# A change to a kernel

A Trainium2 kernel in raw Bass. Each change is traced through the code before it is run; then its result is given, and at the end why.

## The inputs

From the reference program:

~~~python
D_MODEL = 1024
BATCH = 1
SEQ = 1024
DEPTH = 1
PLE_DIM = 256
D_CONF = D_MODEL // 2
D_SC = D_MODEL // 2
N_GROUPS_CONF = 8
N_GROUPS_SC = 8
CONF_KERNEL = 31
SC_KERNEL = 3
FFN_KERNEL = 3
D_FF = 2816
EPS = 1e-6
W_IN_COLS = 2 * D_CONF + 3 * D_SC + 2 * D_MODEL
GRID_W = 64
CTX_LEN = 256
D_MIX = D_MODEL
D_ATTN = D_MIX // 2
D_POOL = D_MIX - D_ATTN
MLA_HEADS = 4
QK_NOPE_DIM = 128
QK_ROPE_DIM = 64
QK_HEAD_DIM = QK_NOPE_DIM + QK_ROPE_DIM
V_HEAD_DIM = D_ATTN // MLA_HEADS
Q_LORA_RANK = 256
KV_LORA_RANK = 128
ROPE_AXIS_DIM = QK_ROPE_DIM // 2
ROPE_BASE = 10000.0
POOL_WINDOWS = (2, 4, 8, 16)
POOL_GROUPS = len(POOL_WINDOWS)
POOL_GROUP_DIM = D_POOL // POOL_GROUPS
Q_BLOCK = 128
NORM_EPS = 1e-6
OFF_CQ = 0
OFF_CKV = OFF_CQ + Q_LORA_RANK
OFF_KR = OFF_CKV + KV_LORA_RANK
OFF_GA = OFF_KR + QK_ROPE_DIM
OFF_PIN = OFF_GA + D_ATTN
OFF_GP = OFF_PIN + D_POOL
D_IN_PROJ = OFF_GP + D_POOL
_drawn_inputs = setup_inputs
def setup_inputs(seed=0):
    out = dict(first_inputs(seed))
    for name, value in second_inputs(seed + 1).items():
        if name != "x":
            out[name + "_2"] = value
    return out
def setup_inputs(seed=0):
    import zlib
    import numpy as np
    out = dict(_drawn_inputs(seed))
    spreads = {}
    factors = {'b_gate': 8.0,
     'conv_a_b': 4.79,
     'ln_a_g': 3.21,
     'ln_a_b': 8.0,
     'conv_f_b': 6.214,
     'g_ple': 7.987,
     'ctx_2': 8.0,
     'c_ctx_2': 8.0,
     'b_mod_2': 5.488,
     'norm_g_2': 3.107,
     'q_lora_g_2': 8.0,
     'w_uq_2': 4.478,
     'kv_lora_g_2': 8.0,
     'q_norm_g_2': 8.0,
     'k_norm_g_2': 8.0,
     'pool_scale_2': 4.412}
    for name, (base, spread) in spreads.items():
        noise = np.random.default_rng([zlib.crc32(name.encode()), seed]).standard_normal(out[name].shape)
        drawn = base * np.exp(spread * noise) if base else spread * noise
        out[name] = __import__('jax').numpy.asarray(drawn.astype(out[name].dtype))
    for name, factor in factors.items():
        out[name] = (out[name] * factor).astype(out[name].dtype)
    return out
~~~

## The kernel

This version passes the check below. Parts that the changes do not touch are left out, as marked.

~~~python
import concourse.bass as bass
from concourse import mybir
from contextlib import ExitStack
F32 = mybir.dt.float32
F32R = mybir.dt.float32r
ALU = mybir.AluOpType
ACT = mybir.ActivationFunctionType
AX = mybir.AxisListType
P = 128
S = 1024
D = 1024
KD = D // P
H = 512
# ... lines 14 to 16 left out
DFF = 2816
NF = DFF // P
NDC = 6
PAIRS = NF - 2
# ... lines 21 to 23 left out
NKEY = S + CTX
KT = NKEY // P
HEADS, NOPE, ROPE, VD = 4, 128, 64, 128
QH = NOPE + ROPE
# ... lines 28 to 33 left out
ROWS = [
    [("conv_a_w", 124), ("conv_a_b", 4)],
    [("b_gate", 16), ("ln_a_g", 4), ("ln_a_b", 4), ("conv_b_w", 12), ("g_ffn", 8), ("conv_f_b", 22),
     ("g_ple", 8), ("g_final", 8), ("norm_g_2", 8), ("b_mod_2", 24), ("q_lora_g_2", 2),
# ... lines 38 to 40 left out
COL = {}
for _b, _bin in enumerate(ROWS):
    _at = _b * P
    for _name, _n in _bin:
        COL[_name] = _at
# ... lines 46 to 75 left out
def ds(i, n=1):
    return bass.ds(i, n)
def build_program(nc, A, out, ydram, fdram):
# ... lines 79 to 103 left out
    ones = at("ones", [P, P], F32, o_c + 512)
    tab = at("tab", [P, 3 * P], F32, o_c + 1024)
    small = at("small", [P, 128], F32, o_c + 2560)
    cs = at("silu_c", [P, KD, 2], F32, o_c + 3072)
    mod_sb = at("mod_sb", [P, 24, 2], F32, o_c + 3200)
    rotm = at("rotm", [ROPE, ROPE], F32, o_c + 3392)
# ... lines 110 to 144 left out
    cosb = at("cosb", [ROPE, S], F32, o_xah)
    sinb = at("sinb", [ROPE, S], F32, o_xah + KB4)
# ... lines 147 to 152 left out
    krot = at("k_rot", [ROPE, NKEY], F32, o_r + 27648)
    ckvT = at("ckv_t", [P, NKEY], F32, o_t)
    krT = at("kr_t", [ROPE, NKEY], F32, o_t + 5120)
    sqkr = at("sq_kr", [ROPE, NKEY], F32, o_t + 10240)
# ... lines 157 to 172 left out
    sqk = at("sq_head", [P, NKEY], F32, o_xbh + 53248)
    qwork = at("q_rope_work", [P, S], F32, o_xbh + 58368)
# ... lines 175 to 182 left out
    PS = nc.alloc_psum_tensor("ps", [P, 4096], F32)
    ST, SC, MODB = 2048, 3584, 3072
    sems = {}
    def sem(name):
        if name not in sems:
            sems[name] = nc.alloc_semaphore(name)
        return sems[name]
# ... lines 190 to 195 left out
    def col(name, k, p=P):
        return tab[0:p, COL[name] + k:COL[name] + k + 1]
    def dcol(name, k):
        return tab[:, ds(k + COL[name])]
    def tile(x, k, a=0, b=1024):
        if isinstance(k, int):
            return x[:, k, a:b]
        return x[:, ds(k), a:b].rearrange("p o n -> p (o n)")
# ... lines 204 to 214 left out
    def wsum_part(r):
        return wsum[:, r, H:S]
    def comb_source(u, n):
        return raw_part(u, {0: 0, 1: 1, 6: 3}[n]) if n in (0, 1, 6) else wsum_part({2: 1, 3: 2, 4: 0, 5: 3}[n])
    def comb_source_ready(engine, q, u, n):
        if n == 0:
            engine.wait_ge(sem(f"st_raw{u % 2}"), q * 128 + 64 * (u // 2 + 1))
        elif n in (2, 3, 5):
            engine.wait_ge(sem("st_sum"), q * 16 + (4 * u + {2: 2, 3: 3, 5: 4}[n]))
# ... lines 224 to 229 stand in the diff
        return slice(H * (n % 2), H * (n % 2 + 1)), n // 2
    def free(job):
        return pair_free[job.slot], job.half() + 1
    def settle(engine):
        engine.wait_ge(sem("consts_in"), 48)
    def sync_program(sp):
        def load(slab, dst_cols, src, first=False):
            if not first:
                sp.wait_ge(split_done, slab.val(-1))
            sp.dma_start(dst_cols, src).then_inc(raw_in[slab.slot], 16)
        def slab8(slab, w, c, first=False):
            load(slab, raw[:, slab.slot, :].rearrange("p (k n) -> p k n", n=P),
                 w[:, ds(c, P)].rearrange("(k p) n -> p k n", p=P), first)
        def slabk(slab, w, kts, c, n=P, r0=0):
            load(slab, raw[:, slab.slot, 0:kts * n].rearrange("p (k n) -> p k n", n=n),
                 w[ds(r0, kts * P), ds(c, n)].rearrange("(k p) n -> p k n", p=P))
        w_in, w_up, w_down = A["w_in"][0], A["w_up"][0], A["w_down"][0]
        L = Lin(SLABS["glu"])
        def x_rows(t, n, arrived):
            sp.dma_start(xn[:, t:t + n, :], A["x"][0, t * P:(t + n) * P, :].rearrange("(t p) f -> p t f", p=P)).then_inc(sem(arrived), 16)
        x_rows(0, 1, "load_in0")
        sp.dma_start(gbc[:, :], A["g_mix"][0:1, :].to_broadcast([P, D])).then_inc(sem("consts_in"), 16)
# ... lines 252 to 268 left out
        def x_columns(u, m):
            to = xcols[u][:, m, :] if isinstance(m, int) else xcols[u][:, ds(m), :].rearrange("p o n -> p (o n)")
            sp.dma_start(to.rearrange("p (t f) -> p t f", f=P),
                         A["x"][0, :, ds(m * P + u * 4 * P, P)].rearrange("(t p) f -> p t f", p=P)).then_inc(sem(f"load_in{u}"), 16)
        for name, c, w2, a, b, off in (("mix_b", 3584, A["w_b_out"][0], 0, 3, 5), ("mix_b", 3584, A["w_b_out"][0], 3, 8, -3),
                                       ("mix_a", 2560, A["w_a_out"][0], 0, 2, 0), ("mix_a", 2560, A["w_a_out"][0], 2, 6, 0),
                                       ("mix_a", 2560, A["w_a_out"][0], 6, 8, 0)):
# ... lines 276 to 284 left out
        with sp.Fori(0, KD // 2) as q:
            for u in range(2):
                slab8(Lin(SLABS["wo"] + u, 2, q), A["w_o"][0], q * (2 * P) + u * P)
# ... lines 288 to 290 left out
        def comb_raw(i, u, tile_col):
            for r in range(4):
                sp.dma_start(raw_part(u, r).rearrange("p (k n) -> p k n", n=P),
                             w_up[H * (r % 2):H * (r % 2 + 1), ds(tile_col + DFF * (r // 2), P)].rearrange("(k p) n -> p k n", p=P)
                             ).then_inc(sem(f"st_raw{u % 2}"), 16)
        def f_store(src, t):
            sp.wait_ge(sem("f_ready"), t + 1)
            to = fdram[t] if isinstance(t, int) else fdram[ds(t, 1)].rearrange("o p n -> (o p) n")
            sp.dma_start(to, src[:, 0:S]).then_inc(sem("f_out"), 16)
# ... lines 300 to 316 left out
        with sp.Fori(0, (PAIRS - 2) // 2) as q:
# ... lines 318 to 321 left out
        sp.wait_ge(sem("st_split"), 7 * (PAIRS - 1))
        down_slab(0, 0)
        down_slab(0, 1)
        f_store(T[1], NF - 2)
        sp.wait_ge(sem("f_out"), 16 * (NF - 1))
        sp.wait_ge(sem("st_done"), 4 + 7 * PAIRS - 3)
        f_load(0)
        sp.wait_ge(sem("st_done"), 4 + 7 * PAIRS)
        sp.dma_start(cstage[:, :, :], A["ctx_2"][0].rearrange("(t p) f -> p t f", p=P)).then_inc(sem("ctx_p_in"), 16)
        sp.dma_start(pstage[:, :, :], A["p"][0, 0].rearrange("(t p) f -> p t f", p=P)).then_inc(sem("ctx_p_in"), 16)
# ... lines 332 to 341 stand in the diff
                    sp.wait_ge(sem("f_out"), 16 * NF)
                f_load({7: 3, 11: 4, 19: 5}[n])
        for u in range(2):
            slabk(Lin(SLABS["w_ple"] + u), A["w_ple"][0], 2, u * H, H)
        with sp.Fori(0, KD // 2) as q:
            for u in range(2):
                slab8(Lin(SLABS["ple"] + u, 2, q), A["w_ple_gate"][0], q * (2 * P) + u * P)
        w2 = A["w_in_2"][0]
        L = Lin(SLABS["mla_in"])
# ... lines 351 to 353 left out
        sp.dma_start(cosb[:, :], A["rope_cos"]).then_inc(sem("rope_in"), 16)
        sp.dma_start(sinb[:, :], A["rope_sin"]).then_inc(sem("rope_in"), 16)
# ... lines 356 to 366 left out
        for u in range(2):
            slab = Lin(SLABS["w_pool"] + u)
            load(slab, raw[:, slab.slot, 0:2 * P].rearrange("p (g n) -> p g n", n=P),
                 A["w_pool_2"][0, 2 * u:2 * u + 2].rearrange("g p n -> p g n"))
        for n, gq in enumerate(GROUPS):
            slab8(Lin(SLABS["pool"] + n), w2, OFF_GP + gq * P)
        w_kv, w_q = A["w_ukv_2"][0], A["w_uq_2"][0]
# ... lines 374 to 392 left out
        sp.dma_start(csq[:, :], A["rope_q"]).then_inc(sem("rope_in"), 16)
# ... lines 394 to 396 left out
        slab8(L, A["w_out_2"][0], 0)
        slab8(L + 1, A["w_out_2"][0], P)
# ... lines 399 to 402 left out
        for m in range(2, 8):
            slab8(L + m, A["w_out_2"][0], m * P)
# ... lines 405 to 410 left out
    def pool_program(pool, n_slabs):
        def split(slab, first=False, lag=0, hi=None, lo=None, n=1024):
# ... lines 413 to 420 left out
            nc.gpsimd.tensor_tensor(small[:, 106 + slab.slot:107 + slab.slot], ones[:, 0:1], ones[:, 0:1], ALU.mult)
# ... lines 422 to 441 left out
        for begin, end, lag in ((2, SLABS["ffn"] + 4, 0), (SLABS["ple"], SLABS["w_pool"], 0),
                                (SLABS["pool"], SLABS["heads"], 0),
                                (SLABS["out"] + 2, n_slabs, 0)):
            if begin == SLABS["ple"]:
                comb_token_lo(0)
                comb_token_lo(1)
                with pool.Fori(0, PAIRS // 4) as q:
# ... lines 449 to 452 left out
                pool.wait_ge(sem("st_done"), 4 + 7 * PAIRS - 2)
                split(L)
                f_low(0)
                pool.wait_ge(sem("st_done"), 4 + 7 * PAIRS)
# ... lines 457 to 462 left out
                for u in range(2):
                    cols = slice(u * H, u * H + H)
# ... lines 465 to 469 left out
            if begin == SLABS["out"] + 2:
# ... lines 471 to 477 left out
                for h in range(HEADS):
                    for t in range(8):
                        pool.wait_ge(sem("rs"), 8 * h + t + 1)
# ... lines 481 to 489 left out
    def tensor_program(pe):
        mm = nc.tensor.matmul
        def split_products(dst, whk, wlk, rhk, rlk, first, last, begun=None):
            n = len(dst)
            done = None
            for w, r, f, l in ((whk, rhk, True, False), (whk, rlk, False, False), (wlk, rhk, False, True)):
                for j in range(n):
                    ins = mm(dst[j], w, r[j], start=first and f, stop=last and l)
# ... lines 498 to 502 left out
        def gemm(job, slab, rh, rl, kts, wcol, new_slab=True, n=1024, each_k=None, waited=KD, order=None,
# ... lines 504 to 510 left out
            for n_k, k in enumerate(order):
# ... lines 512 to 515 left out
                if weights is None:
                    w = slice(wcol(k), wcol(k) + P)
# ... lines 518 to 526 left out
        def warm(n, bank=6):
            for _ in range(n):
                mm(PS[:, H * bank:H * (bank + 1)].rearrange("p (t n) -> p t n", n=P), ones[:, :],
                   ident[:, :].unsqueeze(1).to_broadcast([P, 4, P]), start=True, stop=True)
# ... lines 531 to 538 left out
        def column_sums(src, n, at_col, ready, count):
            pe.wait_ge(ready, count)
            for t in range(n):
                last = mm(PS[:, SC + at_col + t:SC + at_col + t + 1], src[:, t * P:(t + 1) * P],
                          ones[:, 0:1], start=True, stop=True)
            last.then_inc(sem("cols_pe"), 1)
        def broadcast(dg, n, count):
            pe.wait_ge(sem("diag"), count)
            d = dg.rearrange("p t n -> p (t n)")
            for a in range(0, n * P, H):
                b = min(a + H, n * P)
                last = mm(PS[:, ST + a:ST + b], ones[:, :], d[:, a:b], start=True, stop=True)
# ... lines 551 to 558 left out
        def glu_half(u, c, ks):
            J, L = Lin(JOBS["glu"] + u), Lin(SLABS["glu"] + u)
            q = slice(H * c, H * (c + 1))
# ... lines 562 to 607 left out
        for a in (0, H):
            last = mm(PS[:, ST + a:ST + a + H], ones[:, :], T[1][:, a:a + H], start=True, stop=True)
# ... lines 610 to 635 left out
            per = 8 // kts
            for m in range(KD):
                if sums is not None and m >= 3:
                    sums(m - 3)
                if between is not None:
                    between(m)
                gemm(J + m, L + m // per, hi, lo, kts, lambda k: k * (P * per) + (m % per) * P, new_slab=m % per == 0,
                     begins=begins if m == 0 else 1, each_k=(sem("f_lo"), 4 * c - 2) if m == 0 else None)
        def mod_columns(g, macs):
# ... lines 645 to 651 stand in the diff
        J, L = Lin(JOBS["ffn"]), Lin(SLABS["ffn"])
        def up_sums(n):
            if n == 6:
                column_sums(rbc, 8, 0, sem("ss_done"), 9)
        def up_scale(n):
            if n == 4:
                broadcast(T[3][:, 0:1024].rearrange("p (t n) -> p t n", n=P), 8, 2)
        gemm(J, L, XBh, XBl, KD, w8, each_k=(sem("fx_lo"), 0), between=up_sums)
        gemm(J + 1, L + 1, XBh, XBl, KD, w8, between=up_scale)
        for k in range(2, 4):
            gemm(J + k, L + k, XBh, XBl, KD, w8)
        def combination(q, u, n):
# ... lines 664 to 673 left out
            else:
                pe.wait_ge(sem("st_read"), q * 40 + (10 * u + (1, 3, 4, 6, 7, 9)[n - 1]))
# ... lines 676 to 681 left out
            for k in range(4):
                w = slice(cols.start + k * P, cols.start + (k + 1) * P)
                for i, (wp, bp) in enumerate(((whi, bh), (whi, bl), (wlo, bh))):
                    last = mm(o, wp[:, s, w], bp[:, k, :], start=k == 0 and i == 0, stop=k == 3 and i == 2)
            last.then_inc(sem("st_done"), 1)
        pe.wait_ge(pair_free[0], (Lin(JOBS["ffn"]) + 4).half())
        with pe.Fori(0, PAIRS // 4) as q:
# ... lines 689 to 696 left out
        pe.wait_ge(sem("st_copied"), PAIRS + 1)
        pe.wait_ge(sem("st_read"), 10 * PAIRS + 4)
        for k in range(4):
# ... lines 700 to 703 left out
            for m in range(2):
                w = slice(k * 2 * P + m * P, k * 2 * P + m * P + P)
# ... lines 706 to 712 left out
        for t in range(2):
            pe.wait_ge(sem("cs_ready"), t + 1)
            transposes(Lin(JOBS["ctx"] + t), [cstage[:, t, k * P:(k + 1) * P] for k in range(KD)])
        for k in range(2):
            pe.wait_ge(sem("ctx_p_in"), 32)
            transposes(Lin(JOBS["p"] + k), [pstage[:, t, k * P:(k + 1) * P] for t in range(8)])
        def columns_due(c):
            def hook(m):
                of = 8 * c + m - 3
# ... lines 722 to 728 stand in the diff
        def square_sums(m):
            pe.wait_ge(sem("fx_sq"), 9 + m)
            for t in range(8):
                last = mm(PS[:, SC + 128 + 8 * m + t:SC + 129 + 8 * m + t], T[1 + 2 * (m % 2)][:, t * P:(t + 1) * P],
                          ones[:, 0:1], start=True, stop=True)
            last.then_inc(sem("cols_pe") if m == KD - 1 else sem("ss_done"), 1)
        def end_sums(n):
            if n in (2, 4):
                square_sums(n // 2 + 5)
        ffn_down(NDC - 1, 3, square_sums)
        def p_product(J, m):
            gemm(J, None, XAh[:, 4:6, :], XAl[:, 4:6, :], 2, lambda k: (k, slice(m * P, m * P + P)), new_slab=False,
# ... lines 741 to 749 left out
        def part_sums(src, at_col, final=False):
            for t in range(8):
                last = mm(PS[:, SC + at_col + t:SC + at_col + t + 1], src[:, t * P:(t + 1) * P], ones[:, 0:1], start=True, stop=True)
# ... lines 753 to 768 left out
        def key_tile(u, k):
            if u == 0:
                pe.wait_ge(sem("h_lo"), k + 2)
            j, w = J + 2 + u, slice(k * P, (k + 1) * P)
# ... lines 773 to 789 left out
        def key_sums(n):
            if n == 4:
                pe.wait_ge(sem("lora_sq"), 4)
                for t in range(KT):
                    mm(PS[:, SC + 32 + t:SC + 33 + t], sqkr[:, t * P:(t + 1) * P], ones[0:ROPE, 0:1], start=True, stop=True)
# ... lines 795 to 808 left out
        for a in (0, H):
            last = mm(PS[0:ROPE, ST + a:ST + a + H], rotm[:, :], krT[:, a:a + H], start=True, stop=True)
# ... lines 811 to 817 left out
        for n, gq in enumerate(GROUPS):
            gemm(J + 2 * n, L + n, XBh, XBl, KD, w8)
            pe.wait_ge(sem("branch2_lo"), n + 1)
            gemm(J + (2 * n + 1), None, XAh[:, 4 + gq:5 + gq, :], XAl[:, 4 + gq:5 + gq, :], 1,
                 lambda k: (gq, slice(0, P)), new_slab=False, weights=(wpoolh, wpooll))
        def three(out, wh, wl, rh, rl, first=True, final=True):
            f = mm(out, wh, rh, start=first, stop=False)
            mm(out, wh, rl, start=False, stop=False)
            return f, mm(out, wl, rh, start=False, stop=final)
        def key_product(h, c):
            w = slice(0, NOPE)
            slot = Lin(SLABS["heads"] + h).slot
            k = slice(H * c, min(H * (c + 1), NKEY))
            first, last = three(PS[:, k], whi[:, slot, w], wlo[:, slot, w], CKh[:, k], CKl[:, k])
            if c == 0:
                first.then_inc(slab_begun, 1)
            return last
# ... lines 835 to 843 stand in the diff
            k0, k1 = ((0, 4), (4, 8), (8, 10))[j]
            if j == 2:
                pe.wait_ge(sem("kbc_read"), 3 * h + 1)
            for k in range(k0, k1):
                o = H * (5 + j % 2) + (k - k0) * P
                last = mm(PS[:, o:o + P], rcp[:, k:k + 1].to_broadcast([P, P]), ident[:, :], start=True, stop=True)
            last.then_inc(sem("kbc"), 1)
        def query_product(h, c, col, at_bank, sums=None):
            slot = Lin(SLABS["heads"] + h).slot
            q = slice(H * c, H * (c + 1))
            for k in range(2):
                w = slice(NOPE + 2 * P * k + col, NOPE + 2 * P * k + col + P)
                o = PS[:, H * (at_bank + c):H * (at_bank + c + 1)]
                mm(o, whi[:, slot, w], CQh[:, k, q], start=k == 0, stop=False)
                if sums is not None:
                    key_sum(sums + 2 * k)
                mm(o, whi[:, slot, w], CQl[:, k, q], start=False, stop=False)
                if sums is not None:
                    key_sum(sums + 2 * k + 1)
                last = mm(o, wlo[:, slot, w], CQh[:, k, q], start=False, stop=k == 1)
# ... lines 864 to 877 left out
        def scores(g, a, k0, k1, sums=None):
            q = slice(P * (2 * (g % 4) + a), P * (2 * (g % 4) + a + 1))
            o = PS[:, NKEY * a + k0:NKEY * a + k1]
            k = slice(k0, k1)
            mm(o, QNh[:, q], KNh[:, k], start=True, stop=False)
            if sums is not None:
                query_sum(sums)
            mm(o, QNh[:, q], KNl[:, k], start=False, stop=False)
            if sums is not None:
                query_sum(sums + 1)
            mm(o, QNl[:, q], KNh[:, k], start=False, stop=False)
            if sums is not None:
                query_sum(sums + 2)
            mm(o, QRs[:, q], KRs[:, k], start=False, stop=False)
            if sums is not None:
                query_sum(sums + 3)
            return mm(o, QRs[:, q], KRl[:, k], start=False, stop=True)
        def pv(g):
# ... lines 896 to 899 left out
            o = PS[:, SC:SC + 2 * P]
            v = slice(VD * (h % 2), VD * (h % 2 + 1))
            for k in range(KT):
                if k % 4 == 0:
                    pe.wait_ge(sem("pt_lo"), 6 * g + 4 + k // 4)
                mm(o, Vh[:, k, v], PTh[:, k, :], start=k == 0, stop=False)
                mm(o, Vh[:, k, v], PTl[:, k, :], start=False, stop=False)
                last = mm(o, Vl[:, k, v], PTh[:, k, :], start=False, stop=k == KT - 1)
# ... lines 908 to 911 left out
        for h in range(HEADS):
# ... lines 913 to 945 left out
            if h % 2 == 0:
                pe.wait_ge(sem("kn_lo"), 3 * h + 3)
                pe.wait_ge(sem("qr_f"), h + 1)
                wv = slice(5 * P, 7 * P)
                for i in range(KT // 2):
                    for k in (2 * i, 2 * i + 1):
                        keys = slice(k * P, (k + 1) * P)
                        o = PS[:, H * (2 + i) + 2 * P * (k % 2):H * (2 + i) + 2 * P * (k % 2 + 1)]
                        mm(o, CKh[:, keys], whi[:, L.slot, wv], start=True, stop=False)
                        mm(o, CKh[:, keys], wlo[:, L.slot, wv], start=False, stop=False)
                        last = mm(o, CKl[:, keys], whi[:, L.slot, wv], start=False, stop=True)
# ... lines 957 to 963 left out
            if h % 2 == 0:
                pe.wait_ge(sem("v_lo"), 5 * (h // 2) + 3)
            scores(g, 0, 1024, 1280)
            scores(g, 1, 0, 256)
            pe.wait_ge(sem("k_rcp"), h + 1)
            if h % 2 == 0:
                pe.wait_ge(sem("v_lo"), 5 * (h // 2 + 1))
            if h:
# ... lines 972 to 981 stand in the diff
            for g in range(4 * h + 1, 4 * h + 4):
                pe.wait_ge(sem("s_read"), 2 * g - 1)
                scores(g, 0, 0, 512)
                if g > 4 * h + 1:
                    turn(g - 1, 0)
                scores(g, 0, 512, 1024)
                if g == 4 * h + 1:
                    turn(g - 1, 0)
                turn(g - 1, 1)
# ... lines 991 to 1025 left out
                last.then_inc(sem("yt_pe"), 1)
    def one(f):
        return f[0], 1
    cqs = at("sq_cq", [P, 2, S], F32, o_xah + 4 * KB4)
    var, sd, rcp = small[:, 0:16], small[:, 16:32], small[:, 32:48]
    ssq, c_ss = small[:, 48:56], small[:, 56:58]
    Gx, Gc, gfn = small[:, 64:72], small[:, 72:80], small[:, 80:88]
    rql, rqs = small[:, 88:96], small[:, 96:104]
    eps_col = small[:, 64:65]
# ... lines 1035 to 1041 stand in the diff
        def root(n, count):
            act.wait_ge(sem("var"), count)
            fn(sd[:, 0:n], var[:, 0:n], ACT.Sqrt).then_inc(sem("sd"), 1)
        act.dma_start(ident[:, :], A["ident"]).then_inc(sem("consts_in"), 16)
        act.dma_start(rotm[:, :], A["rotate"]).then_inc(sem("consts_in"), 16)
        act.wait_ge(sem("consts_set"), 2)
        fn(sd[:, 12:13], ones[:, 0:1], ACT.Sqrt)
        def x_square(t):
            act.wait_ge(*((sem("load_in0"), 16), (sem("load_in1"), 16), (sem("xn_in2"), 16), (sem("load_in0"), 32), (sem("load_in1"), 32))[t if t < 2 else t // 2 + 1])
# ... lines 1051 to 1066 left out
        for b, bin_ in enumerate(ROWS):
            r = 0
            for name, n in bin_:
                src = A[name]
                if name in ("q_norm_g_2", "k_norm_g_2"):
                    act.dma_start(rows[r:r + 1, b, :], src[0:1, 0:P]).then_inc(sem("rows_in"), 16)
                    act.dma_start(rows[r + 1:r + 2, b, 0:ROPE], src[0:1, P:QH]).then_inc(sem("rows_in"), 16)
                    if name == "q_norm_g_2":
                        for u in range(2):
                            act.dma_start(rows[r + 1:r + 2, b, ROPE:P].rearrange("r (a u j) -> r a u j", u=2, j=16)[:, :, u, :],
# ... lines 1077 to 1094 left out
        for k, name in enumerate(("c_2", "c_ctx_2")):
            fn(cs[:, :, k], tab[:, COL[name]:COL[name] + KD], ACT.Silu).then_inc(sem("cs"), 1)
# ... lines 1097 to 1107 left out
        def gate_sigmoid(name, a, b, c0):
            with act.Fori(a, b) as m:
# ... lines 1110 to 1112 left out
                fn(T[0][:, 0:S], pair(J), ACT.Sigmoid, bias=dcol("b_gate", m + c0)).then_inc(*one(free(J)))
# ... lines 1114 to 1125 left out
        for i in range(4):
            act.wait_ge(sem("ln_n"), i + 1)
            fn(conv[:, i, :], conv[:, i, :], ACT.Silu, scale=col("ln_a_g", i), bias=col("ln_a_b", i)).then_inc(sem("a_silu"), 1)
# ... lines 1129 to 1149 left out
        def token_combs(ks):
            act.wait_ge(job_done, JOBS["ffn"])
            for k in ks:
                for to, u in ((2, 0), (1, 1)) if k < 4 else ((3, 0), (0, 1)):
                    fn(tcf[:, to, k % 4, :], R[:, k, H * u:H * (u + 1)], ACT.Copy, scale=col("g_ffn", k)).then_inc(sem("tc_act"), 1)
# ... lines 1155 to 1188 left out
        def comb_out(q, u, final=False):
# ... lines 1190 to 1192 left out
            act.wait_ge(sem("st_read"), q * 40 + (10 * u + 9))
# ... lines 1194 to 1203 left out
            act.wait_ge(sem("st_read"), q * 40 + (10 + 10 * u + 8))
            act.wait_ge(sem("f_out"), t * 16)
            fn(T[1][:, 0:S], T[0][:, 0:S], ACT.Identity, scale=dcol("conv_f_w", t), bias=dcol("conv_f_b", t)).then_inc(sem("fc_tap"), 1)
            if not final:
                weight_hi(q, g + 10)
        with act.Fori(0, PAIRS // 4 - 1) as q:
            for u in range(4):
                comb_out(q, u)
        for u in range(4):
# ... lines 1213 to 1236 stand in the diff
                    act.wait_ge(sem("ctx_p_in"), 32)
                    if t == 0:
                        act.wait_ge(sem("st_read"), 10 * PAIRS + 10)
                    else:
                        act.wait_ge(sem("c_sq"), 1)
                    fn(rbc[:, :], cstage[:, t, :], ACT.Square, accum_out=c_ss[:, t:t + 1]).then_inc(sem("c_sq"), 1)
# ... lines 1243 to 1249 stand in the diff
                    fn(ctxT[:, :, t * P:(t + 1) * P], pair(J).rearrange("p (m n) -> p m n", n=P), ACT.Copy).then_inc(*one(free(J)))
                for k in range(2):
                    J = Lin(JOBS["p"] + k)
                    act.wait_ge(job_done, J.val(1))
                    fn(XAh[:, 4 + k, :], pair(J), ACT.Copy).then_inc(sem("pt_hi"), 1)
        for m in range(KD):
            act.wait_ge(*free(Lin(JOBS["ffn_end"] + m)))
            fn(XBh[:, m, :], R[:, m, :], ACT.Copy, scale=col("g_ple", m)).then_inc(sem("fx_hi"), 1)
            act.wait_ge(sem("mod_pe"), MODG)
# ... lines 1259 to 1265 left out
        for m in range(8):
            fn(ctxT[:, m, :], ctxT[:, m, :], ACT.Identity, scale=Gc[:, m:m + 1], bias=mod_sb[:, m, 1:2]).then_inc(sem("hc_f"), 1)
# ... lines 1268 to 1287 left out
        def rope_out(j, a, b):
            act.wait_ge(job_done, j.val(1))
            fn(sqkr[:, a:b], pair(j, 0, b - a, ROPE), ACT.Square).then_inc(sem("lora_sq"), 1)
            fn(krT[:, a:b], pair(j, 0, b - a, ROPE), ACT.Copy, scale=col("k_norm_g_2", 1, ROPE)).then_inc(*one(free(j)))
# ... lines 1292 to 1294 left out
        for m in range(8):
            act.wait_ge(sem("h_n"), m + 1)
            fn(XBh[:, m, :], hT[:, m, :], ACT.Identity, bias=mod_sb[:, m, 0:1]).then_inc(sem("h_hi"), 1)
# ... lines 1298 to 1326 left out
        for n, gq in enumerate(GROUPS):
# ... lines 1328 to 1333 left out
            act.dma_start(inv[:, :], A["inv_cnt"][gq:gq + 1, :].to_broadcast([P, S])).then_inc(sem("inv_in"), 16)
# ... lines 1335 to 1351 left out
        def exponentials(g, a):
            t = 2 * (g % 4) + a
            act.wait_ge(sem("nbias"), 2 * g + a + 1)
            fn(Pr[a][:, :], Pr[a][:, :], ACT.Exp, scale=rqs[:, t:t + 1], bias=nbias[:, a:a + 1],
               accum_out=rsum4[:, t % 4:t % 4 + 1]).then_inc(sem("p_exp"), 1)
        for h in range(HEADS):
            before = 4 * h - 1
            for c in range(3):
                if h:
                    turned_hi(before, c)
                k = slice(H * c, min(H * (c + 1), NKEY))
                act.wait_ge(sem("kn_pe"), 3 * h + c + 1)
                fn(KNh[:, k], PS[:, k], ACT.Copy, scale=col("k_norm_g_2", 0)).then_inc(sem("kn_hi"), 1)
            for c in range(3):
                k = slice(H * c, min(H * (c + 1), NKEY))
                act.wait_ge(sem("kn_lo"), 3 * h + c + 1)
                fn(sqk[:, k], PS[:, k], ACT.Square).then_inc(sem("kn_sq"), 1)
            if h:
                turned_hi(before, 3)
            else:
                for v in range(2):
                    fn(KRs[ROPE * v:ROPE * (v + 1), :], krot[:, :], ACT.Copy).then_inc(sem("kr_hi"), 1)
            act.wait_ge(sem("rope_pe"), h + 1)
            fn(qwork[ROPE:P, :], PS[0:ROPE, 3 * H:5 * H], ACT.Square).then_inc(sem("qr_sq"), 1)
# ... lines 1376 to 1382 left out
            fn(sqk[:, 0:H], PS[:, 0:H], ACT.Square).then_inc(sem("qn_sq"), 1)
            if h == 0:
                act.wait_ge(sem("kr_lo"), 1)
                fn(KRl[ROPE:P, :], f32(KRl[0:ROPE, :]), ACT.Copy).then_inc(sem("kr_lo"), 1)
# ... lines 1387 to 1389 left out
            fn(QRs[0:ROPE, :], qwork[0:ROPE, :], ACT.Copy).then_inc(sem("qr_hi"), 1)
            act.wait_ge(sem("k_var"), h + 1)
            fn(ksd, kvar, ACT.Sqrt, scale=1.0 / QH, bias=eps_col).then_inc(sem("k_sd"), 1)
            act.wait_ge(sem("qn_lo"), 2 * h + 2)
            fn(sqk[:, H:S], PS[:, H:S], ACT.Square).then_inc(sem("qn_sq"), 1)
# ... lines 1395 to 1426 left out
    def vector_program(dve):
        tt, ts, stt = nc.vector.tensor_tensor, nc.vector.tensor_scalar, nc.vector.scalar_tensor_tensor
        marks = [0]
        steps = [0]
        def link(ins):
            steps[0] += 1
            ins.then_inc(sem("chain"), 1)
            dve.wait_ge(sem("chain"), steps[0])
        def after_all(s, k):
            marks[0] += 1
            c = 58 + marks[0] % 6
            nc.vector.memset(small[:, c:c + 1], 0.0).then_inc(s, k)
        def rstd(n, width, cols, count, roots, dg=None, dcount=None, at_col=0, to=None, src=None):
            dve.wait_ge(sem("cols_pe"), cols)
            ts(var[:, 0:n], PS[:, SC + at_col:SC + at_col + n] if src is None else src, 1.0 / width, EPS, ALU.mult, ALU.add).then_inc(sem("var"), 1)
            dve.wait_ge(sem("sd"), count)
            to = rcp[:, 0:n] if to is None else to
            link(nc.vector.reciprocal(to, sd[:, 0:n]))
            if dg is not None:
                diagonals(dg, n, to)
        def diagonals(dg, n, src):
            tt(dg, ident[:, :].unsqueeze(1).to_broadcast([P, n, P]), src.unsqueeze(2).to_broadcast([P, n, P]),
               ALU.mult).then_inc(sem("diag"), 1)
        nc.vector.memset(rows[:, :, :], 0.0).then_inc(sem("consts_set"), 1)
        nc.vector.memset(ones[:, :], 1.0).then_inc(sem("consts_set"), 1)
# ... lines 1452 to 1454 left out
        def x_rcp(t):
            dve.wait_ge(sem("row_sd"), t + 1)
            nc.vector.reciprocal(rcp[:, t:t + 1], sd[:, t:t + 1]).then_inc(sem("chain"), 1)
            steps[0] += 1
# ... lines 1459 to 1461 left out
        for t in range(9):
            if t < 8:
                dve.wait_ge(sem("chain"), t + 1)
# ... lines 1465 to 1479 left out
        after_all(sem("mod_mac"), 1)
        after_all(sem("mod_read"), 1)
        def tap(i, k, count):
            if k == 0:
                ts(tile(conv, i), tile(gpad, i, 0, S), dcol("conv_a_w", i), dcol("conv_a_b", i),
                   ALU.mult, ALU.add).then_inc(sem("conv_tap"), 1)
            else:
                dve.wait_ge(sem("conv_tap"), count)
                stt(tile(conv, i), tile(gpad, i, k, k + S), dcol("conv_a_w", i + 4 * k), tile(conv, i),
# ... lines 1489 to 1506 stand in the diff
            J = Lin(JOBS["glu"], 2, i)
            dve.wait_ge(*free(J))
            dve.wait_ge(job_done, J.val(2))
            tt(tile(gpad, i, LPAD, LPAD + S), pair(J + 1), T[0][:, 0:S], ALU.mult).then_inc(*one(free(J + 1)))
            dve.wait_ge(*free(J + 1))
        glu_product(0)
        dve.wait_ge(sem("tab_pe"), 1)
        nc.vector.tensor_copy(tab[:, :], PS[:, ST:ST + 3 * P]).then_inc(sem("tab_ready"), 1)
# ... lines 1515 to 1630 left out
        def token_comb(n):
            to, a, b, ready = ((2, 1, 2, 8), (1, 0, 1, 16), (0, 0, 2, 16), (3, 3, 0, 16))[n]
# ... lines 1633 to 1635 left out
            tt(tcf[:, to, :, :], tcf[:, a, :, :], tcf[:, b, :, :], ALU.subtract).then_inc(sem("tc_dve"), 1)
# ... lines 1637 to 1643 left out
        def taps(t):
            for w in range(1, TAPS_F):
                dve.wait_ge(sem("fc_tap"), t * 3 + w)
                stt(T[1][:, 0:S], T[0][:, w:w + S], dcol("conv_f_w", t + NF * w), T[1][:, 0:S],
# ... lines 1648 to 1658 left out
        def first_product(t):
            dve.wait_ge(sem("gelu"), t + 1)
            tt(T[1][:, 0:S], T[1][:, 0:S], T[2][:, 0:S], ALU.mult).then_inc(sem("f_ready"), 1)
        def weight_sums(q, u):
# ... lines 1663 to 1666 left out
            if not isinstance(q, int) or q or u:
# ... lines 1668 to 1674 left out
        def comb_pair(q, u, following):
            t = q * 4 + (u + 2)
            first, second = slice(0, H), slice(H, S)
# ... lines 1678 to 1681 left out
            def step(ins):
                ins.then_inc(sem("st_read"), 1)
            def after(k):
                dve.wait_ge(sem("st_read"), q * 40 + (10 + 10 * u + k))
# ... lines 1686 to 1699 left out
            dve.wait_ge(sem("f_ready"), t)
# ... lines 1701 to 1713 left out
            tt(T[1][:, 0:S], T[1][:, 0:S], T[2][:, 0:S], ALU.mult).then_inc(sem("f_ready"), 1)
# ... lines 1715 to 1717 left out
        after_all(sem("st_read"), 10)
# ... lines 1719 to 1735 left out
        with dve.Fori(0, PAIRS // 4 - 1) as q:
            for u in range(4):
                comb_pair(q, u, (q, u + 1))
        q = PAIRS // 4 - 1
# ... lines 1740 to 1755 left out
        for c in range(NDC - 1):
# ... lines 1757 to 1759 left out
                    dve.wait_ge(sem("pt_hi"), k + 1)
                    tt(XAl[:, 4 + k, :], pair(J), f32(XAh[:, 4 + k, :]), ALU.subtract).then_inc(*one(free(J)))
            for m in range(8):
                down(c, m)
                if mod_rows_at(c, m):
                    for r in mod_rows_at(c, m):
                        g, k = r // 8, r % 8
                        if r == 0:
                            dve.wait_ge(sem("f_out"), 16 * NF)
# ... lines 1769 to 1776 stand in the diff
                dve.wait_ge(job_done, J.val(1))
                tt(R[:, m, :], pair(J), R[:, m, :], ALU.add).then_inc(*one(free(J)))
            if m >= 1:
                dve.wait_ge(sem("fx_hi"), 8 + m)
                stt(XBl[:, m - 1, :], R[:, m - 1, :], col("g_ple", m - 1), f32(XBh[:, m - 1, :]), ALU.mult, ALU.subtract).then_inc(sem("fx_lo"), 1)
        dve.wait_ge(sem("cols_pe"), 3)
        link(nc.vector.tensor_reduce(tmp8, PS[:, SC + 128:SC + 192].rearrange("p (m t) -> p t m", t=8), AX.X, ALU.add))
        rstd(8, D, 3, 3, 3, T[0][:, 0:1024].rearrange("p (t n) -> p t n", n=P), src=tmp8)
        read_mod(MODG - 1)
        dve.wait_ge(sem("mod_read"), 7)
        gfc = tab[:, COL["g_final"]:COL["g_final"] + 8]
        ngc = tab[:, COL["norm_g_2"]:COL["norm_g_2"] + 8]
        link(ts(tmp8b, mod_sb[:, 8:16, 1], 1.0, None, ALU.add))
        tt(Gc, tmp8b, ngc, ALU.mult).then_inc(sem("gx_ready"), 1)
        link(ts(tmp8, mod_sb[:, 8:16, 0], 1.0, None, ALU.add))
# ... lines 1792 to 1822 left out
        link(nc.vector.tensor_reduce(tot, PS[:, SC:SC + 32].rearrange("p (s u t) -> p s t u", s=2, u=2), AX.X, ALU.add))
        ts(var[:, 0:8], tot[:, 0, :], 1.0 / D, EPS, ALU.mult, ALU.add).then_inc(sem("chain"), 1)
        steps[0] += 1
# ... lines 1826 to 1831 left out
        for m in range(9):
            if m < 8:
                stt(hT[:, m, :], R[:, m, :], Gx[:, m:m + 1], PS[:, ST:ST + S], ALU.mult, ALU.mult).then_inc(sem("h_n"), 1)
            if m >= 1:
                dve.wait_ge(sem("h_hi"), m)
                dve.wait_ge(sem("h_n"), m)
                stt(XBl[:, m - 1, :], hT[:, m - 1, :], mod_sb[:, m - 1, 0:1], f32(XBh[:, m - 1, :]),
# ... lines 1839 to 1846 left out
        link(nc.vector.tensor_copy(krc, PS[:, SC + 32:SC + 32 + KT]))
# ... lines 1848 to 1856 left out
        tt(U3[0:ROPE, 0:S], PS[0:ROPE, ST:ST + S], sinb[:, :], ALU.mult).then_inc(sem("krot_mul"), 1)
# ... lines 1858 to 1861 left out
        tt(krot[:, 0:S], krot[:, 0:S], U3[0:ROPE, 0:S], ALU.add).then_inc(sem("krot_done"), 1)
# ... lines 1863 to 1870 left out
        for at_n, gq in enumerate(GROUPS):
# ... lines 1872 to 1874 left out
            for s in range(gq + 1):
# ... lines 1876 to 1880 left out
                if at_n == 0 and s == 1:
                    rstd(8, 256, 6, 6, 5, at_col=16, to=rql)
# ... lines 1883 to 1892 left out
            dve.wait_ge(sem("branch2_hi"), at_n + 1)
            tt(XAl[:, 4 + gq, :], pl[:, :], f32(XAh[:, 4 + gq, :]), ALU.subtract).then_inc(sem("branch2_lo"), 1)
        for at_n, gq in enumerate(GROUPS):
            J = Lin(JOBS["pool"] + 2 * at_n)
            dve.wait_ge(job_done, J.val(2))
            dve.wait_ge(*free(J))
            dve.wait_ge(sem("branch2_lo"), 4 + at_n)
            stt(pl[:, :], pair(J + 1), col("pool_scale_2", gq), sgp[:, :], ALU.mult, ALU.mult).then_inc(sem("pool_ready"), 1)
            after_all(*one(free(J + 1)))
# ... lines 1902 to 1910 stand in the diff
            o = H * (5 + j % 2)
            cols = slice(P * a, P * (a + 1))
            tt(PTl[:, k0:k1, cols], PS[:, o:o + (k1 - k0) * P].rearrange("p (t n) -> p t n", n=P),
               f32(PTh[:, k0:k1, cols]), ALU.subtract).then_inc(sem("pt_lo"), 1)
        def maxima(g, a):
            t = 2 * (g % 4) + a
            dve.wait_ge(sem("s_done"), 2 * g + a + 1)
            if g >= 1:
# ... lines 1919 to 1924 left out
        def inverse(g, a):
            t = 2 * (g % 4) + a
            dve.wait_ge(sem("p_exp"), 2 * g + a + 1)
            nc.vector.reciprocal(rsum4[:, t % 4:t % 4 + 1], rsum4[:, t % 4:t % 4 + 1]).then_inc(sem("rs"), 1)
        def gated(g):
            h, p = g // 4, g % 4
            dve.wait_ge(sem("pv_done"), g + 1)
            part = ga[:, h, :].rearrange("p (q t) -> p t q", t=8)[:, 2 * p:2 * p + 2, :]
            tt(part, PS[:, SC:SC + 2 * P].rearrange("p (t q) -> p t q", t=2), part, ALU.mult).then_inc(sem("o_read"), 1)
        for h in range(HEADS):
            before = 4 * h - 1
            def key_lo(c):
# ... lines 1937 to 1942 stand in the diff
                stt(QNl[:, q], PS[:, q], col("q_norm_g_2", 0), f32(QNh[:, q]), ALU.mult, ALU.subtract).then_inc(sem("qn_lo"), 1)
            if h:
                inverse(before, 1)
                turned_lo(before, 0)
            key_lo(0)
            key_lo(1)
            if h:
                turned_lo(before, 1)
# ... lines 1951 to 1958 left out
            tt(qwork[0:ROPE, :], PS[ROPE:P, 3 * H:5 * H], csq[ROPE:P, :], ALU.mult).then_inc(sem("chain"), 1)
            if h:
                turned_lo(before, 4)
            tt(PS[0:ROPE, 3 * H:5 * H], PS[0:ROPE, 3 * H:5 * H], csq[0:ROPE, :], ALU.mult).then_inc(sem("chain"), 1)
            steps[0] += 2
            if h == 0:
                dve.wait_ge(sem("kr_hi"), 2)
                tt(KRl[0:ROPE, :], krot[:, :], f32(KRs[0:ROPE, :]), ALU.subtract).then_inc(sem("kr_lo"), 1)
            query_lo(0)
            dve.wait_ge(sem("chain"), steps[0])
            tt(qwork[0:ROPE, :], PS[0:ROPE, 3 * H:5 * H], qwork[0:ROPE, :], ALU.add).then_inc(sem("qr_f"), 1)
            if h:
                turned_lo(before, 5)
            dve.wait_ge(sem("ksum_pe"), h + 1)
            tt(kvar, PS[:, SC + 256:SC + 256 + KT], krc, ALU.add).then_inc(sem("k_var"), 1)
# ... lines 1974 to 1981 stand in the diff
                for i in range(KT // 2):
                    dve.wait_ge(sem("v_hi"), 5 * (h // 2) + i + 1)
                    tt(Vl[:, 2 * i:2 * i + 2, :], PS[:, H * (2 + i):H * (3 + i)].rearrange("p (t n) -> p t n", t=2),
                       f32(Vh[:, 2 * i:2 * i + 2, :]), ALU.subtract).then_inc(sem("v_lo"), 1)
            dve.wait_ge(sem("qsum_pe"), h + 1)
            tt(tmp8, PS[:, SC + 272:SC + 280], rql, ALU.mult).then_inc(sem("qf"), 1)
            dve.wait_ge(sem("qf"), h * 4 + 1)
            tt(tmp8, tmp8, rql, ALU.mult).then_inc(sem("qf"), 1)
# ... lines 1990 to 2020 left out
        for m in range(8):
# ... lines 2022 to 2027 left out
            stt(yout[:, m % 2, :], pair(J), mod_sb[:, 16 + m, 0:1], ybuf[:, m, :], ALU.mult, ALU.add).then_inc(sem("yo_ready"), 1)
# ... lines 2029 to 2045 left out
_NAMES = ("x", "p", "g_mix", "w_in", "b_gate", "conv_a_w", "conv_a_b", "ln_a_g", "ln_a_b", "w_a_out", "conv_b_w",
          "w_b_out", "w_o", "g_ffn", "w_up", "conv_f_w", "conv_f_b", "w_down", "g_ple", "w_ple", "w_ple_gate",
          "g_final", "c_2", "ctx_2", "c_ctx_2", "w_mod_2", "b_mod_2", "norm_g_2", "w_in_2", "q_lora_g_2", "w_uq_2",
          "kv_lora_g_2", "w_ukv_2", "q_norm_g_2", "k_norm_g_2", "w_pool_2", "pool_scale_2", "w_out_2")
def shape_constants():
# ... lines 2051 to 2056 left out
    rot = np.zeros((ROPE, ROPE), np.float32)
# ... lines 2058 to 2062 left out
    return {
# ... lines 2064 to 2067 left out
        "rope_q": np.ascontiguousarray(np.concatenate([np.cos(ang), np.sin(ang) * np.where(np.arange(ROPE) % 32 < 16, -1.0, 1.0)], -1)
# ... lines 2069 to 2071 left out
def kernel(**inputs):
# ... lines 2073 to 2076 left out
    arrays, A = {}, {}
    for name, a in [(n, inputs[n]) for n in _NAMES] + list(shape_constants().items()):
        a = np.ascontiguousarray(a)
        arrays[f"in_{name}"] = a
        A[name] = nc.dram_tensor(f"in_{name}", a.shape, mybir.dt.from_np(a.dtype), kind="ExternalInput").ap()
    out = nc.dram_tensor("out_x", (1, S, D), F32, kind="ExternalOutput").ap()
    ydram = nc.dram_tensor("y_scratch", (8, P, S), F32, kind="Internal").ap()
    fdram = nc.dram_tensor("f_scratch", (NF, P, S), F32, kind="Internal").ap()
    build_program(nc, A, out, ydram, fdram)
    r = run_bass_kernel_spmd(nc, [arrays], core_ids=[0])
    return r.results[0]["out_x"]
~~~

## The check

Each version is built for the chip and then run in the instruction-level simulator with its race detector on. The run must end, and the outputs must be finite and agree with the reference within bounds. A version can fail by a data race, a semaphore race, a deadlock, NaN or inf, wrong values, a read of memory that it has not written, or a refusal by the build. The simulator fills memory that was never written with NaN and refuses most reads of bytes that still belong to an earlier tile.

## Change 1, to the kernel above

~~~diff
--- before.py
+++ after.py
@@ -224,6 +224,8 @@
     def mod_rows_at(c, m):
         j = 8 * c + m - 2
         return range(min(48, (7 * j + 4) // 5), min(48, (7 * (j + 1) + 4) // 5)) if j >= 0 else range(0)
+    def mod_macs(r):
+        return 1 + 2 * min(r, 32) + max(r - 32, 0)
     def mod_row_buffer(r):
         return T[3 * (r % 2)][:, H * (r // 2 % 2):H * (r // 2 % 2 + 1)]
     def ring(n):
@@ -332,10 +334,26 @@
         f_load(1)
         down_slab(0, 2)
         f_store(T[1], NF - 1)
+        def mod_rows(rs):
+            for r in rs:
+                if r == 0:
+                    sp.wait_ge(sem("st_read"), 10 * PAIRS + 10)
+                    sp.wait_ge(sem("f_ready"), NF)
+                if r >= 4:
+                    sp.wait_ge(sem("mod_mac"), mod_macs(r - 3))
+                sp.dma_start(mod_row_buffer(r), A["w_mod_2"][0][(r % 8) * P:(r % 8 + 1) * P, (r // 8) * H:(r // 8 + 1) * H]
+                             ).then_inc(sem(f"modw_in{r % 4}"), 16)
+        mod_rows(range(0, 4))
+        issued = [4]
+        def rows_until(j):
+            to = mod_rows_at(j // 8, j % 8).stop + 1
+            mod_rows(range(issued[0], min(48, to)))
+            issued[0] = max(issued[0], to)
         down_slab(0, 3)
         f_load(2)
         for n in range(4, 4 * (NDC - 1) + 2):
             down_slab(n // 4, n % 4)
+            rows_until(2 * n - 3)
             if n in (7, 11, 19):
                 sp.wait_ge(job_done, down_job({7: 0, 11: 1, 19: 3}[n]).val(8))
                 if n == 19:
@@ -645,7 +663,7 @@
             settle(pe)
             pe.wait_ge(sem("mod_mac"), macs)
             for j in range(4):
-                for n in range(2):
+                for n in range(2 if g < 4 else 1):
                     o = SC + 64 + 2 * j + n
                     last = mm(PS[:, o:o + 1], modacc[g % 2][:, n, j * P:(j + 1) * P], ones[:, 0:1], start=True, stop=True)
             last.then_inc(sem("mod_pe"), 1)
@@ -722,7 +740,7 @@
                 for g in range(MODG):
                     if 8 * g + 7 in mod_rows_at(of // 8, of % 8):
                         pe.wait_ge(sem("mod_read"), g + 1)
-                        mod_columns(g, 16 * (g + 1) + 1)
+                        mod_columns(g, mod_macs(8 * g + 8))
             return hook
         for c in range(1, NDC - 1):
             ffn_down(c, between=columns_due(c))
@@ -835,9 +853,7 @@
         def key_sum(t):
             return mm(PS[:, SC + 256 + t:SC + 257 + t], sqk[:, t * P:(t + 1) * P], ones[:, 0:1], start=True, stop=True)
         def query_sum(t):
-            o = PS[:, SC + 272 + t:SC + 273 + t]
-            mm(o, sqk[:, t * P:(t + 1) * P], ones[:, 0:1], start=True, stop=False)
-            last = mm(o, qwork[:, t * P:(t + 1) * P], lower, start=False, stop=True)
+            last = mm(PS[:, SC + 272 + t:SC + 273 + t], sqk[:, t * P:(t + 1) * P], ones[:, 0:1], start=True, stop=True)
             if t == 7:
                 last.then_inc(sem("qsum_pe"), 1)
         def key_scales(h, j):
@@ -972,10 +988,11 @@
                 pe.wait_ge(sem("pt_lo"), 6 * g)
                 pe.wait_ge(sem("o_read"), g)
             key_scales(h, 0)
-            pe.wait_ge(sem("qn_sq"), 2 * h + 2)
+            pe.wait_ge(sem("q_fold"), 2 * h + 1)
             scores(g, 0, 0, 512, 0)
             key_scales(h, 1)
             key_scales(h, 2)
+            pe.wait_ge(sem("q_fold"), 2 * h + 2)
             scores(g, 0, 512, 1024, 4).then_inc(sem("s_done"), 1)
             scores(g, 1, 256, 768)
             scores(g, 1, 768, 1280).then_inc(sem("s_done"), 1)
@@ -1035,7 +1052,6 @@
     mx, nbias = small[:, 104:106], small[:, 108:110]
     tmp8, tmp8b = small[:, 110:118], small[:, 118:126]
     tot = small[:, 110:126].rearrange("p (s t) -> p s t", s=2)
-    lower = small[:, 126:127]
     rsum4, krc, kvar, ksd = small[:, 10:14], small[:, 48:58], small[:, 66:76], small[:, 76:86]
     def scalar_program(act):
         fn = nc.scalar.activation
@@ -1213,24 +1229,8 @@
             comb_out(PAIRS // 4 - 1, u, u == 3)
         f_hi(0, (2, 3))
         gelu(NF - 1)
-        def mod_rows(rs):
-            for r in rs:
-                if r == 0:
-                    act.wait_ge(sem("st_read"), 10 * PAIRS + 10)
-                    act.wait_ge(sem("f_ready"), NF)
-                if r >= 4:
-                    act.wait_ge(sem("mod_mac"), 2 * r - 5)
-                act.dma_start(mod_row_buffer(r), A["w_mod_2"][0][(r % 8) * P:(r % 8 + 1) * P, (r // 8) * H:(r // 8 + 1) * H]
-                              ).then_inc(sem(f"modw_in{r % 4}"), 16)
-        mod_rows(range(0, 4))
-        issued = [4]
-        def rows_until(c, m):
-            to = min(48, mod_rows_at(c, m).stop + 2)
-            mod_rows(range(issued[0], to))
-            issued[0] = max(issued[0], to)
         for c in range(NDC):
             if 1 <= c:
-                rows_until(c - 1, 3)
                 f_hi(c, range(f_tiles(c)))
             if c == 0:
                 for t in range(2):
@@ -1243,7 +1243,6 @@
                 act.wait_ge(sem("row_var"), 9)
                 fn(sd[:, 8:10], var[:, 8:10], ACT.Sqrt).then_inc(sem("row_sd"), 1)
             if c == 1:
-                rows_until(0, 7)
                 for t in range(2):
                     J = Lin(JOBS["ctx"] + t)
                     act.wait_ge(job_done, J.val(1))
@@ -1489,18 +1488,16 @@
                     ALU.mult, ALU.add).then_inc(sem("conv_tap"), 1)
         def read_mod(g):
             dve.wait_ge(sem("mod_pe"), g + 1)
-            if isinstance(g, int):
-                to, bias = mod_sb[:, 4 * g:4 * g + 4, :], tab[:, COL["b_mod_2"] + 4 * g:COL["b_mod_2"] + 4 * g + 4]
-            else:
-                to, bias = mod_sb[:, ds(g * 4, 4), :], tab[:, ds(g * 4 + COL["b_mod_2"], 4)]
-            tt(to, PS[:, SC + 64:SC + 72].rearrange("p (t n) -> p t n", n=2),
-               bias.unsqueeze(2).to_broadcast([P, 4, 2]), ALU.add).then_inc(sem("mod_read"), 1)
+            n = 2 if g < 4 else 1
+            bias = tab[:, COL["b_mod_2"] + 4 * g:COL["b_mod_2"] + 4 * g + 4]
+            tt(mod_sb[:, 4 * g:4 * g + 4, 0:n], PS[:, SC + 64:SC + 72].rearrange("p (t n) -> p t n", n=2)[:, :, 0:n],
+               bias.unsqueeze(2).to_broadcast([P, 4, n]), ALU.add).then_inc(sem("mod_read"), 1)
         def mod_mac(k, n, w, macs, of):
             acc = modacc[of][:, n, :]
             if k == 0:
                 ts(acc, w, cs[:, 0, n:n + 1], None, ALU.mult).then_inc(sem("mod_mac"), 1)
             else:
-                dve.wait_ge(sem("mod_mac"), macs + (2 * k + n - 1))
+                dve.wait_ge(sem("mod_mac"), macs)
                 stt(acc, w, cs[:, k, n:n + 1], acc, ALU.mult, ALU.add).then_inc(sem("mod_mac"), 1)
         N1 = 12
         def glu_product(i):
@@ -1769,8 +1766,8 @@
                         if k == 4 and g:
                             read_mod(g - 1)
                         dve.wait_ge(sem(f"modw_in{r % 4}"), 16 * (r // 4 + 1))
-                        for n in range(2):
-                            mod_mac(k, n, mod_row_buffer(r), 16 * g + 1, g % 2)
+                        for n in range(2 if g < 4 else 1):
+                            mod_mac(k, n, mod_row_buffer(r), mod_macs(r - 1) + n, g % 2)
         for m in range(KD + 1):
             if m < KD:
                 J = Lin(JOBS["ffn_end"] + m)
@@ -1902,9 +1899,7 @@
             dve.wait_ge(sem("branch2_hi"), 4 + at_n + 1)
             tt(XAl[:, 4 + gq, :], pl[:, :], f32(XAh[:, 4 + gq, :]), ALU.subtract).then_inc(sem("branch2_lo"), 1)
         nc.vector.memset(eps_col, EPS).then_inc(sem("chain"), 1)
-        nc.vector.memset(lower[0:ROPE, :], 0.0).then_inc(sem("chain"), 1)
-        nc.vector.memset(lower[ROPE:P, :], 1.0).then_inc(sem("chain"), 1)
-        steps[0] += 3
+        steps[0] += 1
         def turned_lo(g, j):
             a, k0, k1 = ((0, 0, 4), (0, 4, 8), (0, 8, 10), (1, 0, 4), (1, 4, 8), (1, 8, 10))[j]
             dve.wait_ge(sem("pt_hi_"), 6 * g + j + 1)
@@ -1937,6 +1932,10 @@
                 k = slice(H * c, min(H * (c + 1), NKEY))
                 dve.wait_ge(sem("kn_hi"), 3 * h + c + 1)
                 stt(KNl[:, k], PS[:, k], col("k_norm_g_2", 0), f32(KNh[:, k]), ALU.mult, ALU.subtract).then_inc(sem("kn_lo"), 1)
+            def query_fold(c):
+                q = slice(H * c, H * (c + 1))
+                dve.wait_ge(sem("qn_sq"), 2 * h + c + 1)
+                tt(sqk[ROPE:P, q], sqk[ROPE:P, q], qwork[ROPE:P, q], ALU.add).then_inc(sem("q_fold"), 1)
             def query_lo(c):
                 q = slice(H * c, H * (c + 1))
                 dve.wait_ge(sem("qn_hi"), 2 * h + c + 1)
@@ -1974,8 +1973,10 @@
             query_lo(1)
             dve.wait_ge(sem("qr_hi"), h + 1)
             tt(QRs[ROPE:P, :], qwork[0:ROPE, :], f32(QRs[0:ROPE, :]), ALU.subtract).then_inc(sem("qr_lo"), 1)
+            query_fold(0)
             dve.wait_ge(sem("k_sd"), h + 1)
             nc.vector.reciprocal(rcp[:, 0:KT], ksd).then_inc(sem("k_rcp"), 1)
+            query_fold(1)
             if h:
                 gated(before)
             if h % 2 == 0:
~~~

### Trace

1. Diff inventory.
 - New `mod_macs(r)`: a count for semaphore `mod_mac`.
 - SP gains `mod_rows`/`rows_until`; they fill buffers in T[0]/T[3] and touch `modw_in0..3`.
 - `mod_columns` and its caller: one column set for g >= 4, PSUM SC+64.., new wait count.
 - `query_sum`: one matmul into SC+272+t.
 - PE waits on `q_fold` replace `qn_sq`.
 - `lower` disappears, with its two memsets and two `chain` increments.
 - ACT loses the row DMAs.
 - `read_mod` uses n of 2 or 1; `mod_mac` has a new wait count.
 - `query_fold` is new on DVE: sqk[64:128], qwork[64:128].

2. `mod_macs`. The first increment is `after_all(sem("mod_mac"), 1)`, value 1. Rows 0..31 give two macs each, rows 32..47 one each. After r complete rows the value is 1+2*min(r,32)+max(r-32,0) = `mod_macs(r)`: r=1 gives 3, r=32 gives 65, r=48 gives 81. The old PE wait 16(g+1)+1 agrees at g=0: `mod_macs(8)` = 17. So the function means "value once r rows are finished".

3. Does the DMA wait protect the row buffers? `mod_row_buffer(r)` repeats every 4 rows. Row r overwrites row r-4, and `mod_macs(r - 3)` counts rows 0..r-4 finished. Row 4: 3, row 0 finished. Row 36: `mod_macs(33)` = 66, so row 32's single mac is counted. Closed; the old `2*r-5` equals it for r=4 (3).

4. Can SP block itself? Before rows 0..3 it waits for `st_read` and for `f_ready` at NF, and `f_store(T[1], NF - 1)` just above already waited for NF. At n=4, `rows_until(5)` takes `mod_rows_at(0,5)`: j=3, range(5,6), stop 6, so rows 4,5,6 are issued. Row 6 needs `mod_macs(3)` = 7, rows 0..2, which DVE does by j=1 (m=3). Up to slab 19, slab n feeds jobs 2n and 2n+1, so the jobs up to m=3 need slabs 0 and 1, loaded long before. Middle, n=12: `rows_until(21)`, j=19, stop (140+4)//5=28, rows up to 28; row 28 needs rows 0..24, reached at j=17, job 19, slab 9. Last, n=21: index 39, j=37, the stop caps at 48, so all rows are issued. No cycle appears in the printed lines.

5. Columns and reads for g=4,5. PE writes only n=0 columns, SC+64+2j. `read_mod` slices `[:, :, 0:n]` and writes mod_sb[:,4g:4g+4,0:1]. Printed uses of component 1 are `mod_sb[:, m, 1:2]` for m below 8 and `mod_sb[:, 8:16, 1]`, blocks 0..15, which g<4 fills. The gate uses `mod_sb[:, 16 + m, 0:1]`. Closed.

6. `mod_mac` wait. The call passes `mod_macs(r - 1) + n`; the body does `dve.wait_ge(sem("mod_mac"), macs)`, then `stt(acc, w, ..., acc, ...)`. The accumulator read was written by row r-1's mac n. Which value proves that mac finished?
 By step 2, before row r-1 the value is `mod_macs(r-1)`. Mac n of row r-1 raises it to `mod_macs(r-1)+n+1`. The new wait asks for one less.
 Row 1, n=0: wait for 1, already true from `after_all`; row 0's n=0 mac raises it to 2. Old: 1 + (2*1+0-1) = 2, exactly the producer. Row 1, n=1: new 2, old 3.
 Row 33: `mod_macs(32)` = 65, while row 32's only mac raises it to 66. Here no other mac stands between writer and reader.

7. Does another line order them? Rows 0 and 1 are both in `mod_rows_at(0,2)` (j=0, range(0,2)), so no `down` stands between. Only `dve.wait_ge(sem("modw_in1"), 16)` does, for a DMA issued on SP with no `mod_mac` condition for r<4. For later rows the DMA needed only `mod_macs(r-3)`, which does not reach row r-1. For rows 33 and later, j=23 gives range(33,34) and j=24 gives range(34,36), so rows 34 and 35 run back to back: wait `mod_macs(34)` = 67, row 34's mac gives 68. Nothing printed closes it.

8. Is DVE's program order enough? The Trainium skill, in "VectorE: DVE Perf Modes", says the drain between Vector ops does not make a same-engine read-after-write safe; a semaphore or an intervening op removes the stale reads it measured. Between rows 34 and 35 there is neither. For rows 0/1 the mac of the other column intervenes, but no semaphore states the order. The kernel elsewhere waits for each own result: `link`, `conv_tap`, `qf`. A detector that works from semaphore order has an unordered write and read of `modacc[0][:,0,:]` at row 1, and of `modacc[0][:,0,:]` again at row 35 (g=4).

9. `query_fold`. The old sum was the column sum of sqk plus rows 64..127 of qwork through `lower`. Adding qwork[64:] to sqk[64:] and summing all rows gives the same. Both SBUF inputs start at partition 64, so one quadrant. Fold c waits for `qn_sq` 2h+c+1. The qwork square is earlier on ACT, but its `qr_sq` consumer is among the lines left out.
 Order: fold(1) needs ACT's second square, which needs `k_var` h+1 and `qn_lo` 2h+2; `query_lo(1)` precedes it and `k_rcp` comes before fold(1). PE waits for `q_fold` 2h+1 before t=0..3 and 2h+2 before t=4..7, matching columns 0:512 and 512:1024. No cycle.

10. Removed `lower`: `steps[0] += 1` matches the one remaining `chain` memset. No printed use of `lower` remains.

11. Weighing. Row transfers, column counts and the query fold hold in the printed lines. The accumulate wait is one short on every row with k > 0, first at row 1. It is a same-engine read-after-write without ordering, independent of schedule. The values might still come out right, so a race report is expected ahead of wrong values.

Verdict before the run: it fails with a data race (chance of passing: 7 in 100).

### Result

The version failed with a data race.

~~~text
RaceCondition: Single-core race (core 0)
READ(mod_acc_0_85) without proper synchronization with prior op WRITE(mod_acc_0_85) which is DVE instruction #659, but this READ is only synchronized with DVE instructions through #656.
Prior Instruction I-12454 : DVE TensorScalarPtr wait:S[modw_in0]>=16 out=[dt.float32@mod_acc_0_85_set:[[1024, 128], [1, 512]]] in=[dt.float32@t0_64_set:[[1040, 128], [1, 512]], dt.float32@silu_c_61_set:[[16, 128], [1, 1]]] op0=AluOpType.mult reverse0=False op1=AluOpType.bypass reverse1=False apply_transpose=False is_tensor_scalar_addr=False is_scalar_tensor_tensor=False is_tensor_tensor_scan=False negate_second_output=False  update:S[mod_mac]++1
Current Instruction I-12458 : DVE TensorScalarPtr wait:S[mod_mac]>=1 out=[dt.float32@mod_acc_0_85_set:[[1024, 128], [1, 512]]] in=[dt.float32@t3_67_set:[[1040, 128], [1, 512]], dt.float32@silu_c_61_set+2:[[16, 128], [1, 1]], dt.float32@mod_acc_0_85_set:[[1024, 128], [1, 512]]] op0=AluOpType.mult reverse0=False op1=AluOpType.add reverse1=False apply_transpose=False is_tensor_scalar_addr=False is_scalar_tensor_tensor=True is_tensor_tensor_scan=False negate_second_output=False  update:S[mod_mac]++1
~~~

## Trying a fix

Steps 6 to 8 found this fault. I-12454 is row 0's first mac, DVE #659, raising `mod_mac` to 2; I-12458 is row 1's, waiting for 1, synchronized only through #656. The printed call must pass `mod_macs(r - 1) + n + 1`, which cures every accumulating row.

~~~diff
--- before.py
+++ after.py
@@ -1768,5 +1768,5 @@
                         dve.wait_ge(sem(f"modw_in{r % 4}"), 16 * (r // 4 + 1))
                         for n in range(2 if g < 4 else 1):
-                            mod_mac(k, n, mod_row_buffer(r), mod_macs(r - 1) + n, g % 2)
+                            mod_mac(k, n, mod_row_buffer(r), mod_macs(r - 1) + n + 1, g % 2)
         for m in range(KD + 1):
             if m < KD:
~~~

The waits become 2 and 3 at row 1, 66 at row 33 and 68 at row 35, each the increment of the mac that last wrote that accumulator. All precede the wait on DVE, so no deadlock arises there. The remaining risk is a later fault hidden by this early stop: row transfers against slab loads on SP, or `query_fold` against left-out accesses to `qwork` and `sqk`. Both looked ordered, so passing is likely. Chance of passing: 85 in 100.

The patched version passed the check.

The run confirms the patch in the simulator; the patched version was not run on a chip. It cures the fault at its only printed call: each accumulating mac waits for exactly the mac that wrote its input, and the new row counts and the SP transfers stay. No other printed place has the slip. Of the hunks under the forecast's remaining risk, the row transfers and `query_fold` passed only together with the rest, so neither was tested alone.

## Why change 1 failed

The rule is in the message: a read needs synchronization with the prior write, on one engine too. Before the change, `macs + (2 * k + n - 1)` with `16 * g + 1` from the caller gave the writer's own value on every row and column.

On a chip the reported pair has the n=1 mac between, and one intervening Vector op removed the stale reads measured in "VectorE: DVE Perf Modes". Rows 38 and 39 have no such op: row 39 waits for 71, row 38's mac gives 72. That page calls such a same-engine read-after-write unsafe, so stale values are not ruled out there (not run).

The trace in hindsight. The trace's verdict, a data race, was right, and step 6 decided it. Step 7 is false in "j=24 gives range(34,36)": (175+4)//5 is 35, so j=24 gives only row 34, and row 35 comes with j=25, `range(35, 37)`. Step 8 is therefore false in "Between rows 34 and 35 there is neither": a `down(c, m)` call stands there, its body left out. Rows 35 and 36 are adjacent but have `read_mod(3)` between; 38 and 39 are the first single-mac pair with no op between. The short wait itself holds for row 35 too, and the patched version removes it. The pass also supports steps 4, 5, 9 and 10 in the simulator; step 9 left the `qr_sq` consumer open.

To carry over. When a semaphore target for a chained accumulate is rewritten through a helper that counts whole finished rows, compute the value that the writer's own increment produces and compare it with the wait at the first dependent row and where increments per row change.
